# A change to a kernel

A Trainium2 kernel in raw Bass. Each change is traced through the code before it is run; then its result is given, and at the end why.

## The inputs

From the reference program:

~~~python
D_MODEL = 1024
BATCH = 1
SEQ = 128
DEPTH = 2
DEC_BATCH = 1
DEC_SEQ = 256
PAST_LEN = 128
GRID_W = 64
BLOCK = 128
ROPE_BASE = 10000.0
EPS = 1e-6
NEG_INF = -1e30
N_MOD = 6
POOL_WINDOWS = (2, 4, 8, 16)
POOL_GROUPS = 4
POOL_GROUP_DIM = 128
POOL_WIDTH = POOL_GROUPS * POOL_GROUP_DIM
SWA_HEADS = 8
SWA_KV_HEADS = 2
SWA_GROUP = SWA_HEADS // SWA_KV_HEADS
SWA_HEAD_DIM = 64
SWA_WINDOW = 128
MLA_HEADS = 8
MLA_Q_RANK = 384
MLA_KV_RANK = 256
MLA_NOPE_DIM = 64
MLA_ROPE_DIM = 32
MLA_QK_DIM = MLA_NOPE_DIM + MLA_ROPE_DIM
MLA_V_DIM = 64
N_BRANCHES = 3
BRANCH_A_WIDTH = POOL_WIDTH
BRANCH_B_WIDTH = SWA_HEADS * SWA_HEAD_DIM
BRANCH_C_WIDTH = MLA_HEADS * MLA_V_DIM
IN_WIDTHS = (POOL_WIDTH, SWA_HEADS * SWA_HEAD_DIM, SWA_KV_HEADS * SWA_HEAD_DIM,
             SWA_KV_HEADS * SWA_HEAD_DIM, MLA_Q_RANK, MLA_KV_RANK, MLA_ROPE_DIM,
             N_BRANCHES * D_MODEL)
IN_WIDTH = sum(IN_WIDTHS)
N_EXPERTS = 16
EXPERT_HIDDEN = 1024
CAPACITY_FACTOR = 2
~~~

The reference program's inputs, by name, type and shape:

~~~text
x_prompt: float32 [1, 128, 1024]
x_sample: float32 [1, 256, 1024]
cache_swa_k: float32 [1, 2, 128, 2, 64]
cache_swa_v: float32 [1, 2, 128, 2, 64]
cache_mla_ckv: float32 [1, 2, 128, 256]
cache_mla_krope: float32 [1, 2, 128, 32]
c: float32 [1, 1024]
c_ctx: float32 [1024]
w_mod: float32 [2, 1024, 6144]
b_mod: float32 [2, 6144]
norm1_g: float32 [2, 1024]
norm2_g: float32 [2, 1024]
w_in: float32 [2, 1024, 5024]
pool_w: float32 [2, 4, 128, 128]
pool_scale: float32 [2, 512]
swa_q_g: float32 [2, 64]
swa_k_g: float32 [2, 64]
sink: float32 [2, 8]
mla_q_norm_g: float32 [2, 384]
w_q_b: float32 [2, 384, 768]
mla_kv_norm_g: float32 [2, 256]
w_kv_b: float32 [2, 256, 1024]
mla_q_g: float32 [2, 96]
mla_k_g: float32 [2, 96]
w_br_a: float32 [2, 512, 1024]
w_br_b: float32 [2, 512, 1024]
w_br_c: float32 [2, 512, 1024]
w_out: float32 [2, 1024, 1024]
w_router: float32 [2, 1024, 16]
w_gate: float32 [2, 16, 1024, 1024]
w_up: float32 [2, 16, 1024, 1024]
w_down: float32 [2, 16, 1024, 1024]
~~~

## The kernel

This version passes the check below. Parts that the changes do not touch are left out, as marked.

~~~python
from contextlib import ExitStack
import numpy as np
import concourse.bass as bass
from concourse import mybir
F32 = mybir.dt.float32
ALU = mybir.AluOpType
ACT = mybir.ActivationFunctionType
AX = mybir.AxisListType.X
P = 128
D = 1024
KB = D // P
L = 2
T = 3
TOK = T * P
EPS = 1e-6
SH, SD = 8, 64
MH, MQ, NOPE, ROPE, MV = 8, 96, 64, 32, 64
QR, KVR = 384, 256
NE = 16
CP, CS = 16, 32
SLOTS = 64
USED = CP + CS
NP = NE // 2
# ... lines 24 to 90 left out
def plan_banks(l):
    uses = []
    def use(name, bank):
        uses.append((name, bank))
# ... lines 95 to 97 left out
    for kb in (FRONT + BACK if l else BACK + FRONT):
# ... lines 99 to 120 left out
    for t in range(4):
        for h in range(2):
            use(("wkv", t, h), (1, 3, 5, 1)[t] + h)
        if t < 3:
            for h in range(2):
                use(("tqm", t, h), (7, 0)[h])
    for t in range(4):
        for h in range(2):
            use(("tkm", t, h), ((7, 0), (3, 4), (3, 4), (5, 6))[t][h])
    for m in range(NM):
        for j in range(2):
            use(("sa", m, j), 2 * j)
            use(("sb", m, j), 2 * j + 1)
        if m in (2, 4, 6):
            use(("col", 5 + m // 2), 5)
        for j in range(2):
            use(("x", m, j), 4)
            use(("y", m, j), 5)
        if m == 0:
            use(("gate", 0, 1), 6)
        use(("o", m), 6)
        for j in (2 * m, 2 * m + 1):
            if j != 1:
                use(("gate", j // 8, j % 8), 7)
            use(("br", j // 8, j % 8), 7)
    use(("col", 9), 5)
    for i in (4, 5):
        for v in range(2):
            use(("modb", i, v), 5 + v)
    for j in range(KB):
        use(("gate", 2, j), (7, 0)[j % 2])
        use(("br", 2, j), (1, 2)[j % 2])
    use(("rcon", 0), 3)
    for name, b in ((("wo", 0, 1), 5), (("wo", 1, 1), 6), (("wo", 0, 2), 7), (("xt", 1, 0), 0), (("xt", 1, 1), 1),
                    (("wo", 1, 2), 5), (("rpart", 1), 2), (("xt", 2, 0), 0), (("route", 1), 3), (("wo", 0, 0), 6),
                    (("xt", 2, 1), 1), (("rpart", 2), 2), (("route", 2), 3), (("wo", 1, 0), 7), (("afft", 0), 4),
# ... lines 157 to 162 stand in the diff
        count[bank] += 1
    return where, count
WHERE, MIXED = zip(*(plan_banks(l) for l in range(L)))
MIXED = MIXED[0]
# ... lines 167 to 170 left out
NG = NP // 2
BANKS = [m + NG * k for m, k in zip(MIXED, GROUP)]
def plan_units():
    units = []
    units += [("mod", 1, 1), ("mod", 0, 0), ("mod", 0, 1), ("mod", 2, 0), ("mod", 2, 1), ("seg", 0, 0), ("mod", 1, 0),
              ("mod", 3, 0), ("seg", 1, 1), ("mod", 3, 1), ("seg", 1, 0), ("seg", 0, 1)]
# ... lines 177 to 179 left out
    for b in range(2):
        for h in range(2):
            i = 6 + 2 * b + h
            units += [("mod", i, 0), ("gate", (b, h), 0), ("gate", (b, h), 1), ("br", (b, h), 0), ("mod", i, 1)]
    units += [("gate", (2, 0), 0), ("gate", (2, 0), 1), ("br", (2, 0), 0), ("mod", 4, 0), ("mod", 4, 1), ("mod", 5, 0),
              ("gate", (2, 1), 0), ("gate", (2, 1), 1), ("br", (2, 1), 0), ("mod", 5, 1)]
    units += [("mod", 10, 0), ("mod", 10, 1), ("wo", 0, 0), ("wo", 0, 1), ("mod", 11, 0), ("mod", 11, 1), ("wo", 1, 0),
# ... lines 187 to 216 left out
def hybrid_step(nc, a, outs):
    with ExitStack() as ctx:
        def sb(name, shape):
            return ctx.enter_context(nc.sbuf_tensor(name, shape, F32))
        def sem(name):
            return ctx.enter_context(nc.semaphore(name))
        x = sb("x", [P, T, D])
        hT = sb("hT", [P, KB, TOK])
        xn = sb("xn", [P, T, D])
# ... lines 226 to 231 left out
        cols = sb("cols", [P, L, NCOL])
# ... lines 233 to 236 left out
        shift = [sb(f"shift{k}", [P, KB, 2]) for k in range(2)]
        amp = [sb(f"amp{k}", [P, KB, 2]) for k in range(2)]
# ... lines 239 to 295 left out
        xcur = hT[:, :, :].rearrange("p k n -> p (k n)")[:, 0:KB * 4 * SLOTS].rearrange("p (k e s) -> p k e s", e=4, s=SLOTS)
        th = hT[:, :, :].rearrange("p k n -> p (k n)")[:, KB * 4 * SLOTS:].rearrange("p (h n) -> p h n", n=512)
        gsel = view(16384, T, 4 * SLOTS)
# ... lines 299 to 311 left out
        bank = [ctx.enter_context(nc.psum_tensor(f"bank{b}", [P, 512], F32)) for b in range(8)]
# ... lines 313 to 324 left out
        slotno = cst_("slotno", 2, SLOTS)
# ... lines 326 to 328 left out
        bank_full = [sem(f"bank_full{b}") for b in range(8)]
        bank_read = [sem(f"bank_read{b}") for b in range(8)]
        landed = [sem(f"landed{s}") for s in range(RINGX)]
        resident_in = sem("resident_in")
        first_half_used = sem("first_half_used")
# ... lines 334 to 339 stand in the diff
        layer_in = sem("layer_in")
        bias_in = [sem(f"bias_in{i}") for i in BIASED]
        part_summed = sem("part_summed")
        mod_summed = sem("mod_summed")
        out_done = sem("out_done")
# ... lines 345 to 380 left out
        xpad_zero = sem("xpad_zero")
        gsel_ready = sem("gsel_ready")
        vsel_ready = sem("vsel_ready")
        xcur_front = sem("xcur_front")
        xcur_back = sem("xcur_back")
# ... lines 386 to 390 left out
        def wait_full(e, l, name):
            b, n = turn(l, name)
            e.wait_ge(bank_full[b], n + 1)
            return bank[b]
        def wait_read(e, l, name):
            b, n = turn(l, name)
            e.wait_ge(bank_read[b], n + 1)
        def read(l, name, ins):
            b, _ = turn(l, name)
            ins.then_inc(bank_read[b], 1)
        def in_pair(l, b, gr, c, k):
            return l * BANKS[b] + MIXED[b] + gr * GROUP[b] + c * PAIR[b] + k
        def for_groups(e, body):
            with e.Fori(0, NG - 1) as gr:
                body(gr, True)
            body(NG - 1, False)
        def x_added(e, l, n, t):
            i = 3 * n + t
            b = (BANK_Y, BANK_T)[i % 2]
            e.wait_ge(bank_read[b], in_pair(l, b, NG - 1, 1, i // 2 + (2 if b == BANK_T else 1)) + 1)
        def x_final(e, l):
            for b in (BANK_T, BANK_Y):
                e.wait_ge(bank_read[b], (l + 1) * BANKS[b])
# ... lines 414 to 432 left out
            return landed[s], 16 * (l * LANDS[s] + before + 1)
        def unit_view(u, width=512):
            return ring[:, slot_of(u), :].rearrange("p (k n) -> p k n", n=width)
        @block.sync
# ... lines 437 to 445 stand in the diff
                    sp.wait_ge(first_half_used, l * HALVES + len(FIRSTS) + 6 * (2 * gr + c) + g + 1)
                else:
                    b = (0, 1, 2, 3, 5, 6)[g]
                    sp.wait_ge(bank_full[b], in_pair(l, b, gr, c, PROJECT[b]) + 1)
            def wait_mixing(l, u):
                if u[0] == "mod" and u[1] in SUMMED:
                    sp.wait_ge(mod_summed, 2 * len(SUMMED) * l + SUM_AT[u[1], u[2]])
                elif u in FIRST_AT:
                    sp.wait_ge(first_half_used, l * HALVES + FIRST_AT[u] + 1)
                else:
                    wait_full(sp, l, last_group(u))
            def load_double(l, gr, j):
                s = DOUBLES[j % ND]
                both = more_ring[:, s - RING:s - RING + 2, :] if s >= RING else ring[:, s:s + 2, :]
                sp.dma_start(both, a["w_moe"][l, 2 * gr + j // 12, j % 12].rearrange("p (e n) -> p e n", e=2))\
                    .then_inc(landed[s], 16)
            def load_early(l):
                wait_full(sp, l, ("o", NM - 1))
                for j in range(len(EARLY)):
                    load_double(l, 0, j)
            def load_resident(l):
                wait_full(sp, l, ("rpart", 0))
                wait_full(sp, l, ("modb", 10, 0))
                sp.dma_start(arena[:, :], a["w_moe"][l, NP - 1, 4]).then_inc(resident_in, 16)
            def load_group(l, gr, first, last=False):
                for j in range(len(EARLY) if first else 0, 24):
# ... lines 472 to 474 left out
                    if first and j == ND:
# ... lines 476 to 480 left out
                    elif s >= RING:
                        sp.wait_ge(x_mixed, 3 * (l + 1))
                        sp.wait_ge(xss_ready, 6 * (l + 1))
# ... lines 484 to 488 left out
            for l in range(L):
                for n in ISSUE:
# ... lines 491 to 494 left out
                    elif l > 0:
                        wait_pair(l - 1, NG - 1, 1, 12 - ND + DOUBLES.index(s - s % 2), True)
                    width = unit_width(u)
                    sp.dma_start(ring[:, s, 0:width], a["w_mix"][l, n, :, 0:width]).then_inc(landed[s], 16)
                    if l == 0 and n == ISSUE[RING]:
                        sp.dma_start(const[:, NFIRST:NCONST], a["const"][:, NFIRST:NCONST]).then_inc(tables_in, 16)
# ... lines 501 to 506 left out
            for n in range(2):
                for t in range(T):
                    x_added(sp, L - 1, n, t)
                    dst = outs[0][0] if t == 0 else outs[1][0, (t - 1) * P:t * P]
                    sp.dma_start(dst[:, n * 512:(n + 1) * 512], x[:, t, n * 512:(n + 1) * 512]).then_inc(out_done, 16)
            sp.wait_ge(out_done, 96)
            sp.wait_ge(cache_out, 64 * L)
        @block.gpsimd
        def _(pool):
# ... lines 516 to 523 left out
            for l in range(L):
# ... lines 525 to 581 left out
                nc.gpsimd.memset(xcur[:, :, :, USED:SLOTS], 0.0).then_inc(xpad_zero, 1)
                def values(gr, c):
                    for e in range(2):
                        nc.gpsimd.tensor_tensor(vsel[:, :, e * SLOTS:(e + 1) * SLOTS],
                                                gsel[:, :, (2 * c + e) * SLOTS:(2 * c + e + 1) * SLOTS],
                                                aff[:, :, bass.ds(4 * gr + 2 * c + e, 1)].to_broadcast([P, T, SLOTS]),
                                                ALU.mult).then_inc(vsel_ready, 1)
                pool.wait_ge(gsel_ready, 3 * (l * NG + 1))
                values(0, 0)
                pool.wait_ge(bank_full[BANK_Y], in_pair(l, BANK_Y, 0, 0, 0) + 1)
                values(0, 1)
                with pool.Fori(1, NG) as gr:
                    pool.wait_ge(gsel_ready, 3 * (l * NG + gr + 1))
                    pool.wait_ge(bank_full[BANK_Y], in_pair(l, BANK_Y, gr - 1, 1, 0) + 1)
                    values(gr, 0)
                    pool.wait_ge(bank_full[BANK_Y], in_pair(l, BANK_Y, gr, 0, 0) + 1)
                    values(gr, 1)
        @block.scalar
# ... lines 600 to 606 stand in the diff
                b = sq[0] % 2
                if sq[0] >= 2:
                    act.wait_ge(sq_used, sq[0] - 1)
                dst = sqb[:, b, c0:c0 + n]
                if len(src.shape) == 3:
# ... lines 612 to 618 left out
            def x_stats(l, c0):
                for t in range(T):
                    if l == 0:
                        act.wait_ge(x_in, 32)
# ... lines 623 to 629 left out
            def mod_row(l, i):
                ps = wait_full(act, l, ("mod", i))
                read(l, ("mod", i), F(row_of(i), ps[:, :], ACT.Copy))
            def h_front(l):
                for kb in FRONT[1::2]:
                    ps = wait_full(act, l, ("h1", kb))
                    F(hT[:, kb, 0:P], ps[:, 0:P], ACT.Identity, scale=amp[0][:, kb, 0:1], bias=shift[0][:, kb, 0:1])\
                        .then_inc(front_act, 1)
                act.wait_ge(front_act, 2 * (l + 1))
                for kb in FRONT[1::2]:
                    ps = bank[turn(l, ("h1", kb))[0]]
                    read(l, ("h1", kb), F(hT[:, kb, P:TOK], ps[:, P:TOK], ACT.Identity, scale=amp[0][:, kb, 1:2],
                                          bias=shift[0][:, kb, 1:2]))
# ... lines 643 to 647 left out
            def h_scale(l, kb):
                for k, (lo, hi) in enumerate(((0, P), (P, TOK))):
                    F(hT[:, kb, lo:hi], hT[:, kb, lo:hi], ACT.Identity, scale=amp[0][:, kb, k:k + 1],
                      bias=shift[0][:, kb, k:k + 1]).then_inc(back_ready, 1)
            def exps(l, m, j):
                scale = SD ** -0.5 if m < SH // 2 else MQ ** -0.5
# ... lines 654 to 660 left out
                if m < SH // 2:
                    i = ROW_SINK + m + 4 * j
                    F(esink[:, j, :], negm[:, j, :], ACT.Exp, bias=rows[:, i:i + 1]).then_inc(sink_ready, 1)
                read(l, ("sb", m, j), F(prob[:, j, 512:896], bank[sbk][:, 0:TOK], ACT.Exp, bias=negm[:, j, 2:3],
                                        scale=scale, accum_out=rsum[:, j, 2:3]))
            def gate_tanh(l, b, j):
# ... lines 667 to 669 left out
                read(l, ("gate", b, j), F(tanh_g[:, j % 2, :], ps[:, 0:TOK], ACT.Tanh, scale=0.5))
            for l in range(L):
# ... lines 672 to 687 left out
                for t in range(T):
                    square(wait_full(act, l, ("seg", 0, t))[:, :], 0, 512, False)
                for t in range(T):
                    ps = wait_full(act, l, ("seg", 1, t))
# ... lines 692 to 697 stand in the diff
                    ps = wait_full(act, l, ("seg", 2, t))
                    step(F(qctok[:, t, 256:QR], ps[:, 0:P], ACT.Copy))
                    c0 = 27 + 4 * t
                    act.wait_ge(cseg_read, 3 * l + t + 1)
# ... lines 702 to 707 left out
                for g in range(4):
                    ps = wait_full(act, l, ("u", g))
                    step(F(upad[:, g, 8:8 + P], ps[:, 0:P], ACT.Copy))
                    read(l, ("u", g), F(upad[:, g, 152:408], ps[:, P:TOK], ACT.Copy))
                for t in range(T):
                    ps = wait_full(act, l, ("tkc", t))
                    step(F(kT[:, t * P:(t + 1) * P], ps[:, 0:P], ACT.Copy))
                    read(l, ("tkc", t), F(qcT[:, :, t * P:(t + 1) * P], ps[:, P:512].rearrange("p (b t) -> p b t", t=P),
                                          ACT.Copy))
                ps = wait_full(act, l, ("tkv", 0))
                for t in range(2):
# ... lines 719 to 722 left out
                    else:
                        read(l, ("tkv", 0), ins)
                ps = wait_full(act, l, ("tkv", 1))
                read(l, ("tkv", 1), F(ckvT[:, :, 2 * P:TOK], ps[:, 0:256].rearrange("p (b t) -> p b t", t=P), ACT.Copy))
                for t in range(T):
                    ps = wait_full(act, l, ("tq", t))
                    read(l, ("tq", t), F(qT[:, :, t * P:(t + 1) * P], ps[:, :].rearrange("p (b t) -> p b t", t=P), ACT.Copy))
# ... lines 730 to 802 left out
                def normal_x(t):
                    act.wait_ge(rstd_ready, NPOW * (l + 1) - T + TURN[t] + 1)
                    F(xn[:, t, :], x[:, t, :], ACT.Copy, scale=rstd[:, 95 + t:96 + t]).then_inc(xn2_ready, 1)
# ... lines 806 to 822 left out
                for i in (10, 11):
# ... lines 824 to 826 left out
                    read(l, ("modb", i, 0), F(g2slot[:, (i - 10) * 512:(i - 9) * 512], ps[:, :], ACT.Copy))
                k = 1
                def gathered(gr):
                    for b in (0, 2):
                        act.wait_ge(bank_full[b], in_pair(l, b, gr, 0, 0) + 1)
                        for i in range(2):
                            kb = 2 * b + i
                            v = bank[b][:, i * 256:(i + 1) * 256].rearrange("p (e s) -> p e s", s=SLOTS)
                            F(xcur[:, kb, :, 0:CP], v[:, :, 0:CP], ACT.Identity, scale=amp[k][:, kb, 0:1],
                              bias=shift[k][:, kb, 0:1]).then_inc(xcur_back if b > 1 else xcur_front, 1)
                            F(xcur[:, kb, :, CP:USED], v[:, :, CP:USED], ACT.Identity, scale=amp[k][:, kb, 1:2],
                              bias=shift[k][:, kb, 1:2]).then_inc(bank_read[b] if i else xcur_back if b > 1 else xcur_front, 1)
                def group_step(gr, more):
                    for c in range(2):
                        for h in range(2):
                            b = BANK_G[h]
                            act.wait_ge(bank_full[b], in_pair(l, b, gr, c, PROJECT[b]) + 1)
                            F(th[:, h, :], bank[b][:, :], ACT.Tanh, scale=0.5).then_inc(th_ready, 1)
                        for h in range(2):
                            act.wait_ge(bank_full[BANK_T], in_pair(l, BANK_T, gr, c, h) + 1)
                            F(hidT[:, 4 * h:4 * h + 4, :], bank[BANK_T][:, :].rearrange("p (b t) -> p b t", t=P), ACT.Copy)\
                                .then_inc(bank_read[BANK_T], 1)
                            if h == 0:
                                act.wait_ge(bank_full[BANK_Y], in_pair(l, BANK_Y, gr, c, 0) + 1)
# ... lines 851 to 858 stand in the diff
            V = nc.vector
            step = steps(dve, dve_step)
            ev = [0]
            sq = [0]
            parts = [0]
            def variance(c0, n, width, last=True):
                ins = V.tensor_scalar(var[:, c0:c0 + n], ss[:, c0:c0 + n], 1.0 / width, EPS, ALU.mult, ALU.add)
# ... lines 866 to 878 left out
            def rotate(v, heads, width, table, last):
# ... lines 880 to 891 left out
                last(V.tensor_tensor(v, ra, rb, ALU.add))
            def heads_norm(v, src, r0, heads, width):
                step(V.tensor_tensor(v, src, rstd[:, r0:r0 + heads].unsqueeze(2).to_broadcast([P, heads, width]), ALU.mult))
            def normalise(t):
                wait_rstd()
                V.tensor_scalar(xn[:, t, :], x[:, t, :], rstd[:, t:t + 1], None, ALU.mult).then_inc(xn_ready, 1)
            def mod_row(l, i):
# ... lines 899 to 904 stand in the diff
                b0, g0 = COL_B + 24 * k, (COL_N1, COL_N2)[k]
                def col(c):
                    return cols[:, l, c + lo:c + hi].unsqueeze(2).to_broadcast([P, n, 2])
                step(V.tensor_tensor(shift[k][:, lo:hi, :], v[:, 0:n, :], col(b0), ALU.add))
                b, c = turn(l, ("modcol", name))
                V.scalar_tensor_tensor(amp[k][:, lo:hi, :], v[:, n:2 * n, :], 1.0, col(b0 + KB), ALU.add, ALU.add)\
                    .then_inc(bank_read[b], 1)
                dve.wait_ge(bank_read[b], c + 1)
                V.tensor_tensor(amp[k][:, lo:hi, :], amp[k][:, lo:hi, :], col(g0), ALU.mult).then_inc(cols_ready, 1)
                dve.wait_ge(cols_ready, 2 * l + count)
            def h_raw(l, kb):
                ps = wait_full(dve, l, ("h1", kb))
                read(l, ("h1", kb), V.tensor_copy(hT[:, kb, :], ps[:, 0:TOK]))
                wait_read(dve, l, ("h1", kb))
            def h_scale(l, kb):
                for k, (lo, hi) in enumerate(((0, P), (P, TOK))):
                    V.tensor_scalar(hT[:, kb, lo:hi], hT[:, kb, lo:hi], amp[0][:, kb, k:k + 1], shift[0][:, kb, k:k + 1],
                                    ALU.mult, ALU.add).then_inc(back_ready, 1)
            def h_front(l):
                for kb in FRONT[0::2]:
                    ps = wait_full(dve, l, ("h1", kb))
                    V.tensor_scalar(hT[:, kb, 0:P], ps[:, 0:P], amp[0][:, kb, 0:1], shift[0][:, kb, 0:1], ALU.mult, ALU.add)\
                        .then_inc(front_dve, 1)
                dve.wait_ge(front_dve, 2 * (l + 1))
                for kb in FRONT[0::2]:
                    ps = bank[turn(l, ("h1", kb))[0]]
                    read(l, ("h1", kb), V.tensor_scalar(hT[:, kb, P:TOK], ps[:, P:TOK], amp[0][:, kb, 1:2],
                                                        shift[0][:, kb, 1:2], ALU.mult, ALU.add))
            def merge(l, b, j):
# ... lines 934 to 936 left out
                V.scalar_tensor_tensor(dst, tanh_g[:, j % 2, :], 1.0, ps[:, 0:TOK], ALU.add, ALU.mult)\
                    .then_inc(bank_read[turn(l, ("br", b, j))[0]], 1)
                wait_read(dve, l, ("br", b, j))
                if b:
                    V.tensor_tensor(merged[:, j, :], merged[:, j, :], gated, ALU.add).then_inc(merged_ready, 1)
                else:
                    dve.sem_inc(merged_ready, 1)
# ... lines 944 to 972 left out
            for l in range(L):
# ... lines 974 to 1003 left out
                for t in range(T):
# ... lines 1005 to 1007 left out
                    V.tensor_tensor(qtok[:, t, :].rearrange("p (b j d) -> p j b d", j=2, d=SD),
# ... lines 1009 to 1011 left out
                        .then_inc(bank_read[b], 1)
                    dve.wait_ge(bank_read[b], n + 1)
# ... lines 1014 to 1026 left out
                for t in range(T):
# ... lines 1028 to 1032 left out
                    V.tensor_tensor(k, bank[b][:, 0:P].rearrange("p (h d) -> p h d", d=SD),
                                    rstd[:, c0:c0 + 2].unsqueeze(2).to_broadcast([P, 2, SD]), ALU.mult)\
                        .then_inc(bank_read[b], 1)
                    dve.wait_ge(bank_read[b], n + 1)
# ... lines 1037 to 1048 left out
                    dve.sem_inc(bank_read[b], 1)
# ... lines 1050 to 1062 left out
                def query(t):
# ... lines 1064 to 1068 left out
                    for h in range(2):
                        b, n = turn(l, ("wq", h, t))
                        V.tensor_tensor(v[:, 4 * h:4 * h + 4, :], bank[b][:, 0:QR].rearrange("p (h d) -> p h d", d=MQ),
                                        rstd[:, c0 + 4 * h:c0 + 4 * h + 4].unsqueeze(2).to_broadcast([P, 4, MQ]),
                                        ALU.mult).then_inc(bank_read[b], 1)
                        dve.wait_ge(bank_read[b], n + 1)
# ... lines 1075 to 1080 left out
                def key(t):
# ... lines 1082 to 1085 left out
                    for h in range(2):
                        b, n = turn(l, ("wkv", t, h))
                        dve.wait_ge(v_read, 8 * l + 2 * t + h + 1)
                        V.tensor_tensor(v[:, 4 * h:4 * h + 4, 0:NOPE],
                                        bank[b][:, :].rearrange("p (h c) -> p h c", c=P)[:, :, 0:NOPE],
                                        rstd[:, c0 + 4 * h:c0 + 4 * h + 4].unsqueeze(2).to_broadcast([P, 4, NOPE]),
                                        ALU.mult).then_inc(bank_read[b], 1)
                        dve.wait_ge(bank_read[b], n + 1)
# ... lines 1094 to 1127 left out
                def sum_rows(i, h, qs):
# ... lines 1129 to 1146 left out
                    if 3 in qs:
                        dve.wait_ge(part_summed, parts[0])
                        dve.sem_inc(mod_summed, 1)
# ... lines 1150 to 1188 left out
                def add_mixed(n, t):
                    ps = wait_full(dve, l, ("wo", n, t))
                    V.tensor_tensor(wtmp[:, n, :], ps[:, :], g1b[:, min(t, 1), n * 512:(n + 1) * 512], ALU.mult)\
                        .then_inc(bank_read[turn(l, ("wo", n, t))[0]], 1)
# ... lines 1193 to 1207 left out
                def logits(t):
# ... lines 1209 to 1211 left out
                    V.scalar_tensor_tensor(logit[:, t, :], ps[:, 0:NE], rstd[:, 95 + t:96 + t], rcon[:, min(t, 1), :],
                                           ALU.mult, ALU.add).then_inc(bank_read[b], 1)
                    dve.wait_ge(bank_read[b], n + 1)
# ... lines 1215 to 1242 left out
                def chosen(gr, tiles):
                    for t in tiles:
                        V.tensor_tensor(gsel[:, t, :].rearrange("p (e s) -> p e s", s=SLOTS),
                                        sl1[:, t, bass.ds(4 * gr, 4)].unsqueeze(2).to_broadcast([P, 4, SLOTS]),
                                        slotno[:, min(t, 1), :].unsqueeze(1).to_broadcast([P, 4, SLOTS]),
                                        ALU.is_equal).then_inc(gsel_ready, 1)
# ... lines 1249 to 1268 left out
                slots(0, 1, T)
                chosen(0, (1, 2))
                x_variance(0)
                logits(0)
# ... lines 1273 to 1281 stand in the diff
                        for i in range(2):
                            kb = 2 * b + i
                            v = bank[b][:, i * 256:(i + 1) * 256].rearrange("p (e s) -> p e s", s=SLOTS)
                            V.tensor_scalar(xcur[:, kb, :, 0:CP], v[:, :, 0:CP], amp[k][:, kb, 0:1], shift[k][:, kb, 0:1],
                                            ALU.mult, ALU.add).then_inc(xcur_back if b > 1 else xcur_front, 1)
                            V.tensor_scalar(xcur[:, kb, :, CP:USED], v[:, :, CP:USED], amp[k][:, kb, 1:2],
                                            shift[k][:, kb, 1:2], ALU.mult, ALU.add)\
                                .then_inc(bank_read[b] if i else xcur_back if b > 1 else xcur_front, 1)
                def pair_step(gr, c, more, last=False):
                    for h in range(2):
# ... lines 1292 to 1294 left out
                        V.scalar_tensor_tensor(th[:, h, :], th[:, h, :], 1.0, bank[b][:, :], ALU.add, ALU.mult)\
                            .then_inc(bank_read[b], 1)
                        dve.wait_ge(bank_read[b], in_pair(l, b, gr, c, PROJECT[b]) + 1)
                        b = BANK_U[h]
                        dve.wait_ge(bank_full[b], in_pair(l, b, gr, c, PROJECT[b]) + 1)
                        V.scalar_tensor_tensor(th[:, h, :], th[:, h, :], 0.5, bank[b][:, :], ALU.mult, ALU.mult)\
                            .then_inc(bank_read[b], 1)
                    if more:
                        gathered(gr + 1)
                    def scale(n):
                        b = BANK_D[n]
                        dve.wait_ge(bank_full[b], in_pair(l, b, gr, c, 0) + 1)
                        V.tensor_tensor(osb[:, n * 512:(n + 1) * 512], bank[b][:, :], g2slot[:, n * 512:(n + 1) * 512],
                                        ALU.mult).then_inc(bank_read[b], 1)
                    def add(n):
                        for t in range(T):
                            s = 3 * n + t
                            b = (BANK_Y, BANK_T)[s % 2]
                            i = in_pair(l, b, gr, c, s // 2 + (2 if b == BANK_T else 1)) + 1
                            dve.wait_ge(bank_full[b], i)
                            xs = x[:, t, n * 512:(n + 1) * 512]
                            V.tensor_tensor(xs, xs, bank[b][:, :], ALU.add).then_inc(bank_read[b], 1)
                            dve.wait_ge(bank_read[b], i)
                    scale(0)
                    if last:
                        add(0)
                    scale(1)
                    if not last:
                        add(0)
                    add(1)
                def group_step(gr, more):
                    pair_step(gr, 0, False)
                    if more:
# ... lines 1328 to 1335 stand in the diff
        @block.tensor
        def _(pe):
            mm = nc.tensor.matmul
            turn_over = nc.tensor.transpose
            def begin(l, name):
                b, n = turn(l, name)
                if n:
                    pe.wait_ge(bank_read[b], n)
                return bank[b]
            def done(l, name, ins):
                ins.then_inc(bank_full[turn(l, name)[0]], 1)
            def arrived(l, u):
                pe.wait_ge(*unit_landing(l, u))
            def mod(l, i):
                ps = begin(l, ("mod", i))
                for h in range(2):
                    arrived(l, ("mod", i, h))
                    w = unit_view(("mod", i, h))
                    for q in range(4):
                        ins = mm(ps[32 * q:32 * q + 32, :], cs[:, 4 * h + q, :], w[:, q, :], start=(h == 0), stop=(h == 1))
                    if h == 0:
                        ins.then_inc(first_half_used, 1)
                    else:
                        done(l, ("mod", i), ins)
            def mod_cols(l, k, i, j, last):
                wait_read(pe, l, ("mod", i))
                ps = bank[turn(l, ("modcol", k))[0]]
                for c in range(4):
                    ins = mm(ps[:, 8 * j + 2 * c:8 * j + 2 * c + 2], row_of(i)[:, c * P:(c + 1) * P], pair,
# ... lines 1365 to 1402 left out
            def branch(l, b, j):
# ... lines 1404 to 1414 left out
                for q in range(4):
                    ins = mm(ps[:, 0:TOK], w[:, q, (j % 4) * P:(j % 4 + 1) * P], y[:, q, :], start=(q == 0), stop=(q == 3))
                done(l, ("br", b, j), ins)
            def turn_probs(l, m, j):
                pe.wait_ge(prob_ready, 48 * l + 3 * (2 * m + j) + 3)
                for name, at in (("x", range(4)), ("y", range(4, 7))):
                    ps = begin(l, (name, m, j))
# ... lines 1422 to 1424 left out
                    done(l, (name, m, j), ins)
            def values(l, m):
                o = begin(l, ("o", m))
# ... lines 1428 to 1432 left out
                for j in range(2):
                    mm(o[SD * j:SD * j + SD, 0:P], v(0, j), probT[:, j, 0, :], start=True, stop=True)
                for t in range(3):
                    for j in range(2):
                        ins = mm(o[SD * j:SD * j + SD, P:TOK], v(1 + t, j),
# ... lines 1438 to 1444 stand in the diff
                    n = (512, 512, 416)[s]
                    arrived(l, ("seg", s, h))
                    w = unit_view(("seg", s, h))
                    for t in tiles:
                        ps = begin(l, ("seg", s, t)) if h == 0 else bank[turn(l, ("seg", s, t))[0]]
                        for q in range(4):
# ... lines 1451 to 1455 left out
                                pe.wait_ge(back_ready, 8 * (l + 1))
                            ins = mm(ps[:, 0:n], hT[:, 4 * h + q, t * P:(t + 1) * P], w[:, q, 0:n],
                                     start=(h == 0 and q == 0), stop=(h == 1 and q == 3))
                        if h == 0 and t == 2:
# ... lines 1460 to 1467 stand in the diff
                mod_cols(l, 0, 0, 0, False)
                mod_cols(l, 0, 2, 1, True)
                norm_turn(l, "h1", 0, FRONT)
                segment(0, 0, range(T))
                if l > 0:
                    norm_turn(l, "h1", 0, BACK)
                mod(l, 1)
                mod(l, 3)
                segment(1, 0, (0,))
                begin(l, ("modcol", 2))
# ... lines 1478 to 1484 left out
                for g in range(4):
                    ps = begin(l, ("u", g))
                    for h in range(2):
                        arrived(l, ("seg", 3, h))
                        w = unit_view(("seg", 3, h))
                        for q in range(4):
                            ins = mm(ps[:, 0:TOK], w[:, q, g * P:(g + 1) * P], hT[:, 4 * h + q, :],
# ... lines 1492 to 1494 left out
                    done(l, ("u", g), ins)
                for t in range(T):
                    ps = begin(l, ("tkc", t))
# ... lines 1498 to 1627 left out
                def turn_x(t, h):
# ... lines 1629 to 1635 left out
                    done(l, ("xt", t, h), ins)
                def router(t):
                    for h in range(2):
                        wait_read(pe, l, ("xt", t, h))
                    ps = begin(l, ("rpart", t))
                    for kb in range(KB):
                        c = 32 * (kb % 4)
                        ins = mm(ps[c:c + 32, 0:P], wrA[:, min(t, 1), kb, :], hT[:, kb, t * P:(t + 1) * P],
                                 start=(kb < 4), stop=(kb >= 4))
                    done(l, ("rpart", t), ins)
                def route(t):
                    ps = begin(l, ("route", t))
                    wait_read(pe, l, ("rpart", t))
                    done(l, ("route", t), mm(ps[:, 0:NE], rpart[:, t % 2, :], fold, start=True, stop=True))
                def turn_affinities(k, t0, t1):
                    ps = begin(l, ("afft", k))
# ... lines 1652 to 1654 left out
                    done(l, ("afft", k), ins)
                def turn_slots(k, t0, t1):
                    ps = begin(l, ("slt", k))
                    pe.wait_ge(slot_ready, 2 * l + k + 1)
                    for t in range(t0, t1):
                        ins = turn_over(ps[:, (t - t0) * NE:(t - t0 + 1) * NE], incl[0:NE, t * P:(t + 1) * P], ident[0:NE, 0:NE])
                    done(l, ("slt", k), ins)
                def gate_row(i, s):
                    ps = begin(l, ("modb", i, 0)) if s == 0 else bank[turn(l, ("modb", i, 0))[0]]
                    pe.wait_ge(mod_summed, 2 * len(SUMMED) * l + SUM_AT[i, 1])
# ... lines 1665 to 1671 stand in the diff
                        for i in range(2):
# ... lines 1673 to 1681 stand in the diff
                        for i in range(2):
                            kb = 2 * b + i
                            v = bank[b][:, i * 256:(i + 1) * 256].rearrange("p (e s) -> p e s", s=SLOTS)
                            ins = mm(v[:, :, 0:CP], xn[:, 0, kb * P:(kb + 1) * P],
                                     gsel[:, 0, :].rearrange("p (e s) -> p e s", s=SLOTS)[:, :, 0:CP], start=True, stop=True)
                        ins.then_inc(bank_full[b], 1)
# ... lines 1688 to 1711 left out
                    gate_row(10, k)
                turn_x(0, 1)
                gate_row(11, 0)
                router(0)
# ... lines 1716 to 1728 stand in the diff
                    def project(g, b, h, lhs):
                        if c == 0 and g == 0:
                            pe.wait_ge(xcur_back if h else xcur_front, (l * NG + gr + 1) * 6)
                            for k in (2 * h, 2 * h + 1):
# ... lines 1733 to 1742 left out
                        for q in range(4):
                            for e in range(2):
                                w = arena[:, e * UNIT:(e + 1) * UNIT].rearrange("p (k n) -> p k n", n=512) if resident \
                                    else expert_slot(s + e)
                                ins = mm(bank[b][64 * e:64 * e + 64, :], lhs(e, 4 * h + q), w[:, q, :],
                                         start=(h == 0 and q == 0), stop=(h == 1 and q == 3))
                        ins.then_inc(first_half_used if h == 0 else bank_full[b], 1)
                    def project_up(g, b):
                        for h in range(2):
                            project(g, b, h, lambda e, kb: xcur[:, kb, 2 * c + e, :])
                    def project_down(n, h):
                        project(4 + n, BANK_D[n], h, lambda e, kb: hidT[:, kb, 64 * e:64 * e + 64])
                    def turn_product(h):
                        begin_pair(BANK_T, h)
                        b = BANK_U[h]
                        pe.wait_ge(bank_read[b], in_pair(l, b, gr, c, PROJECT[b]) + 1)
                        for k in range(4):
                            ins = turn_over(bank[BANK_T][:, k * P:(k + 1) * P], th[:, h, k * P:(k + 1) * P], ident)
                        ins.then_inc(bank_full[BANK_T], 1)
                    def turn_values():
                        begin_pair(BANK_Y, 0)
                        pe.wait_ge(vsel_ready, l * 2 * NP + 2 * (2 * gr + c) + 2)
                        for t in range(T):
                            ins = turn_over(bank[BANK_Y][:, t * P:(t + 1) * P], vsel[:, t, :], ident)
                        ins.then_inc(bank_full[BANK_Y], 1)
                    def combine(n):
                        pe.wait_ge(bank_read[BANK_D[n]], in_pair(l, BANK_D[n], gr, c, 0) + 1)
                        for t in range(T):
# ... lines 1771 to 1773 left out
                            mm(bank[b][:, :], selT[:, t * P:(t + 1) * P], osb[:, n * 512:(n + 1) * 512],
                               start=True, stop=True).then_inc(bank_full[b], 1)
# ... lines 1776 to 1782 left out
                    project_down(0, 0)
                    turn_product(1)
                    if last:
                        begin_pair(BANK_T, 2)
                        project_down(0, 1)
# ... lines 1788 to 1793 stand in the diff
                        gather_sample(gr + 1, range(4))
                        gather_prompt(gr + 1)
                    project_down(1, 0)
                    begin_pair(BANK_T, 2)
                    project_down(0, 1)
# ... lines 1799 to 1805 left out
INPUTS = ["x_prompt", "x_sample", "pool_w", "w_router"]
OUTPUTS = [(1, P, D), (1, 2 * P, D), (1, L, P, P), (1, L, P, P), (1, L, P, KVR), (1, L, P, ROPE)]
def mixing_units(v):
    out = np.zeros((L, NU, P, UNIT), np.float32)
    for n, (kind, i, h) in enumerate(UNITS):
        half = slice(h * 512, (h + 1) * 512)
        if kind == "mod":
            w = v["w_mod"][:, half, i * 512:(i + 1) * 512]
        elif kind == "seg":
            c0, c1 = ((512, 1024), (1024, 1536), (1536, 1952), (0, 512))[i]
            w = np.zeros((L, 512, 512), np.float32)
# ... lines 1817 to 1878 left out
~~~

## The check

Each version is built for the chip and then run in the instruction-level simulator with its race detector on. The run must end, and the outputs must be finite and agree with the reference within bounds. A version can fail by a data race, a semaphore race, a deadlock, NaN or inf, wrong values, a read of memory that it has not written, or a refusal by the build. The simulator fills memory that was never written with NaN and refuses most reads of bytes that still belong to an earlier tile. The race detector takes semaphore waits and drains, with what follows from them, as order. Queue order serves between TensorE's matmuls and transposes, except in the row-tile case below; on another engine it does not order a compute instruction's write after an earlier compute instruction's read, whatever the distance. It also counts as data races, when nothing orders them, two engines on one PSUM bank and 32-partition quadrant, reads included; two matmuls from different row tiles of one tiling mode into one bank and quadrant; and two Pool instructions in which different Q7 cores both read or both write the same 16 partitions, the cores being counted from each operand's start partition. A wait on an engine's compute instruction covers its earlier compute instructions. Most reads of SBUF or PSUM bytes last written under another tensor's name are refused, padding included.

## Change 1, to the kernel above

~~~diff
--- before.py
+++ after.py
@@ -157,6 +157,8 @@
                     (("xt", 0, 0), 5), (("slt", 0), 4), (("modb", 10, 0), 6), (("xt", 0, 1), 5), (("modb", 11, 0), 7),
                     (("rpart", 0), 4), (("route", 0), 5), (("afft", 1), 5), (("slt", 1), 5)):
         use(name, b)
+    for b in range(4):
+        use(("prompt", b), 4 + b)
     count, where = [0] * 8, {}
     for name, bank in uses:
         where[name] = (bank, count[bank])
@@ -334,6 +336,7 @@
         x_in = sem("x_in")
         const_in = sem("const_in")
         tables_in = sem("tables_in")
+        cols_in = sem("cols_in")
         rows_in = sem("rows_in")
         front_act = sem("front_act")
         front_dve = sem("front_dve")
@@ -437,9 +440,6 @@
         def _(sp):
             sp.dma_start(cond, a["condT"]).then_inc(const_in, 16)
             sp.dma_start(const[:, 0:NFIRST], a["const"][:, 0:NFIRST]).then_inc(const_in, 16)
-            sp.dma_start(cols[:, :, :], a["cols"]).then_inc(const_in, 16)
-            sp.dma_start(x[:, 0, :], a["x_prompt"][0]).then_inc(x_in, 16)
-            sp.dma_start(x[:, 1:3, :], a["x_sample"][0].rearrange("(t p) d -> p t d", p=P)).then_inc(x_in, 16)
             def wait_pair(l, gr, c, j, last=False):
                 g, h = (j // 2, j % 2) if j < 8 or last else (4 + j % 2, j // 2 - 4)
                 if h == 0:
@@ -600,7 +600,10 @@
         def _(act):
             step = steps(act, act_step)
             F = nc.scalar.activation
-            act.wait_ge(const_in, 48)
+            act.dma_start(x[:, 0, :], a["x_prompt"][0]).then_inc(x_in, 16)
+            act.dma_start(x[:, 1:3, :], a["x_sample"][0].rearrange("(t p) d -> p t d", p=P)).then_inc(x_in, 16)
+            act.dma_start(cols[:, :, :], a["cols"]).then_inc(cols_in, 16)
+            act.wait_ge(const_in, 32)
             F(cs[:, :, :], cond, ACT.Tanh, scale=0.5).then_inc(cond_tanh, 1)
             sq = [0]
             def square(src, c0, n, more):
@@ -692,6 +695,7 @@
                     square(ps[:, 0:P], 0, P, False)
                     step(F(vtok[:, t, :], ps[:, P:2 * P], ACT.Copy))
                     F(qctok[:, t, 0:256], ps[:, 256:512], ACT.Copy).then_inc(cseg_read, 1)
+                act.wait_ge(cols_in, 16)
                 act.wait_ge(rows_in, 16 * (l + 1))
                 act.wait_ge(layer_in, 16 * NLOAD * (l + 1))
                 for t in range(T):
@@ -851,8 +855,28 @@
                                 F(selT, bank[BANK_Y][:, 0:TOK], ACT.Copy).then_inc(bank_read[BANK_Y], 1)
                         if c and more:
                             gathered(gr + 1)
+                def first_samples(b):
+                    act.wait_ge(bank_full[b], in_pair(l, b, 0, 0, 0) + 1)
+                    for kb in (2 * b, 2 * b + 1):
+                        v = bank[b][:, kb % 2 * 256:(kb % 2 + 1) * 256].rearrange("p (e s) -> p e s", s=SLOTS)
+                        F(xcur[:, kb, :, CP:USED], v[:, :, CP:USED], ACT.Identity, scale=amp[k][:, kb, 1:2],
+                          bias=shift[k][:, kb, 1:2]).then_inc(bank_read[b] if kb % 2 else xcur_back if b > 1 else xcur_front, 1)
+                def first_prompts(b):
+                    ps = wait_full(act, l, ("prompt", b))
+                    for i in range(2):
+                        kb = 2 * b + i
+                        ins = F(xcur[:, kb, :, 0:CP], ps[:, i * 64:(i + 1) * 64].rearrange("p (e s) -> p e s", s=CP),
+                                ACT.Identity, scale=amp[k][:, kb, 0:1], bias=shift[k][:, kb, 0:1])
+                        if i == 0:
+                            ins.then_inc(xcur_back if b > 1 else xcur_front, 1)
+                    read(l, ("prompt", b), ins)
+                    wait_read(act, l, ("prompt", b))
+                    act.sem_inc(xcur_back if b > 1 else xcur_front, 1)
                 act.wait_ge(xpad_zero, l + 1)
-                gathered(0)
+                first_samples(0)
+                first_samples(2)
+                first_prompts(0)
+                first_prompts(2)
                 for_groups(act, group_step)
         @block.vector
         def _(dve):
@@ -899,6 +923,7 @@
                 ps = wait_full(dve, l, ("mod", i))
                 read(l, ("mod", i), V.tensor_copy(row_of(i), ps[:, :]))
             def mod_cols(l, k, name, lo, hi, count):
+                dve.wait_ge(cols_in, 16)
                 ps = wait_full(dve, l, ("modcol", name))
                 n = hi - lo
                 v = ps[:, 0:4 * n].rearrange("p (b s) -> p b s", s=2)
@@ -1273,9 +1298,29 @@
                 affinities(0)
                 top(1, 0, P, (0, 1))
                 number(0, P)
+                k = 1
+                def first_samples(b):
+                    dve.wait_ge(bank_full[b], in_pair(l, b, 0, 0, 0) + 1)
+                    for kb in (2 * b, 2 * b + 1):
+                        v = bank[b][:, kb % 2 * 256:(kb % 2 + 1) * 256].rearrange("p (e s) -> p e s", s=SLOTS)
+                        V.tensor_scalar(xcur[:, kb, :, CP:USED], v[:, :, CP:USED], amp[k][:, kb, 1:2],
+                                        shift[k][:, kb, 1:2], ALU.mult, ALU.add)\
+                            .then_inc(bank_read[b] if kb % 2 else xcur_back if b > 1 else xcur_front, 1)
+                def first_prompts(b):
+                    ps = wait_full(dve, l, ("prompt", b))
+                    for i in range(2):
+                        kb = 2 * b + i
+                        ins = V.tensor_scalar(xcur[:, kb, :, 0:CP], ps[:, i * 64:(i + 1) * 64].rearrange("p (e s) -> p e s", s=CP),
+                                              amp[k][:, kb, 0:1], shift[k][:, kb, 0:1], ALU.mult, ALU.add)
+                        if i == 0:
+                            ins.then_inc(xcur_back if b > 1 else xcur_front, 1)
+                    read(l, ("prompt", b), ins)
+                    wait_read(dve, l, ("prompt", b))
+                    dve.sem_inc(xcur_back if b > 1 else xcur_front, 1)
+                dve.wait_ge(xpad_zero, l + 1)
+                first_samples(1)
                 slots(1, 0, 1)
                 chosen(0, (0,))
-                k = 1
                 def gathered(gr):
                     for b in (1, 3):
                         dve.wait_ge(bank_full[b], in_pair(l, b, gr, 0, 0) + 1)
@@ -1328,8 +1373,9 @@
                         dve.wait_ge(vsel_ready, l * 2 * NP + 4 * gr + 4)
                         chosen(gr + 1, TILES)
                     pair_step(gr, 1, more, not more)
-                dve.wait_ge(xpad_zero, l + 1)
-                gathered(0)
+                first_prompts(1)
+                first_samples(3)
+                first_prompts(3)
                 for i in (10, 11):
                     wait_read(dve, l, ("modb", i, 0))
                 for_groups(dve, group_step)
@@ -1438,7 +1484,7 @@
                                  probT[:, j, 1 + 2 * t:3 + 2 * t, :].rearrange("p a b -> p (a b)"),
                                  start=(t == 0), stop=(t == 2))
                 done(l, ("o", m), ins)
-            pe.wait_ge(const_in, 48)
+            pe.wait_ge(const_in, 32)
             pe.wait_ge(cond_ready, 1)
             for l in range(L):
                 def segment(s, h, tiles):
@@ -1460,8 +1506,8 @@
                             ins.then_inc(first_half_used, 1)
                         if h == 1:
                             done(l, ("seg", s, t), ins)
-                mod(l, 0)
                 if l == 0:
+                    mod(l, 0)
                     norm_turn(l, "h1", 0, BACK)
                 mod(l, 2)
                 begin(l, ("modcol", 0))
@@ -1665,7 +1711,7 @@
                     ins = mm(ps[:, :], stream_slots[s], part_sum(i, s), start=(s == 0), stop=(s == 1))
                     if s:
                         done(l, ("modb", i, 0), ins)
-                def gather_sample(gr, bs):
+                def gather_sample(gr, bs, first=False):
                     pe.wait_ge(gsel_ready, 3 * (l * NG + gr) + 2)
                     for b in bs:
                         pe.wait_ge(bank_read[b], in_pair(l, b, gr, 0, 0))
@@ -1673,9 +1719,11 @@
                             kb = 2 * b + i
                             v = bank[b][:, i * 256:(i + 1) * 256].rearrange("p (e s) -> p e s", s=SLOTS)
                             for t in (1, 2):
-                                mm(v[:, :, CP:USED], xn[:, t, kb * P:(kb + 1) * P],
-                                   gsel[:, t, :].rearrange("p (e s) -> p e s", s=SLOTS)[:, :, CP:USED],
-                                   start=(t == 1), stop=(t == 2))
+                                ins = mm(v[:, :, CP:USED], xn[:, t, kb * P:(kb + 1) * P],
+                                         gsel[:, t, :].rearrange("p (e s) -> p e s", s=SLOTS)[:, :, CP:USED],
+                                         start=(t == 1), stop=(t == 2))
+                        if first:
+                            ins.then_inc(bank_full[b], 1)
                 def gather_prompt(gr):
                     pe.wait_ge(gsel_ready, 3 * (l * NG + gr + 1))
                     for b in range(4):
@@ -1716,13 +1764,19 @@
                 route(0)
                 gate_row(11, 1)
                 pe.wait_ge(xn2_ready, 3 * l + 2)
-                gather_sample(0, (0,))
+                gather_sample(0, (0,), True)
                 turn_affinities(1, 0, 1)
-                gather_sample(0, (1, 2))
+                gather_sample(0, (1, 2), True)
                 turn_slots(1, 0, 1)
-                gather_sample(0, (3,))
+                gather_sample(0, (3,), True)
                 pe.wait_ge(xn2_ready, 3 * l + 3)
-                gather_prompt(0)
+                pe.wait_ge(gsel_ready, 3 * (l * NG + 1))
+                for b in range(4):
+                    ps = begin(l, ("prompt", b))
+                    for i in range(2):
+                        ins = mm(ps[:, i * 64:(i + 1) * 64].rearrange("p (e s) -> p e s", s=CP), xn[:, 0, (2 * b + i) * P:(2 * b + i + 1) * P],
+                                 gsel[:, 0, :].rearrange("p (e s) -> p e s", s=SLOTS)[:, :, 0:CP], start=True, stop=True)
+                    done(l, ("prompt", b), ins)
                 def pair_step(gr, c, more, last=False):
                     def begin_pair(b, k):
                         pe.wait_ge(bank_read[b], in_pair(l, b, gr, c, k))
@@ -1788,6 +1842,8 @@
                         combine(0)
                         project_down(1, 0)
                         project_down(1, 1)
+                        if l + 1 < L:
+                            mod(l + 1, 0)
                         combine(1)
                         return
                     if more:
~~~

### Trace

1. Hunks in order.
   - `plan_banks`: four new turns `("prompt", b)` on banks 4 to 7, so `MIXED[4..7]` grow by one.
   - New semaphore `cols_in`.
   - SP drops the loads of `cols` and `x`. ACT issues them instead, on `x_in` and `cols_in`, and waits `const_in` 32 rather than 48.
   - ACT gets a `cols_in` wait in the seg 2 part.
   - ACT: `gathered(0)` becomes `first_samples(0)`, `(2)`, `first_prompts(0)`, `(2)`.
   - DVE `mod_cols` waits `cols_in`.
   - DVE gets the same two helpers. `first_samples(1)` runs before `slots(1, 0, 1)`, and the `xpad_zero` wait moves up with it.
   - DVE: `gathered(0)` becomes `first_prompts(1)`, `first_samples(3)`, `first_prompts(3)`.
   - PE: `const_in` 32; `mod(l, 0)` only at l == 0; `gather_sample` can increment `bank_full`; group 0's prompts go to banks 4 to 7; `mod(l + 1, 0)` sits in the last pair before `combine(1)`.

2. Constants. `const_in` now gets two DMAs of 16, total 32, and both printed waits want 32, so each means that both have landed. The Trainium skill says of DMA semaphores that only the full sum proves that all data landed; these waits ask for the full sum. `x_in` still gets 16 + 16, and `wait_ge(x_in, 32)` matches. Any unseen wait for `const_in` 48 would hang; none is printed.

3. `cols` readers. Is one unguarded? DVE's printed reads are inside `mod_cols`, behind `dve.wait_ge(cols_in, 16)`, and later DVE reads follow it on the queue. ACT waits before its seg 2 work on the constants. Pool's prologue and the other readers are left out. The printed readers are covered.

4. Group 0 counts on banks 0 to 3. Previously each bank got one `bank_full` after samples and prompt. Now `if first: ins.then_inc(bank_full[b], 1)` gives one after the samples, and the prompt no longer touches these banks. Readers wait `in_pair(l, b, 0, 0, 0) + 1`, the same number. `first_samples` gives `xcur_*` 1 at even kb and `bank_read[b]` 1 at odd kb: one `bank_read` per bank, as before. For group 1, `gather_sample(gr + 1, range(4))` has `first=False` and `gather_prompt` posts the single increment. Both paths post one per group.

5. `xcur_front`: `project` wants `(l * NG + gr + 1) * 6`. Old: three per bank, two banks, 6. New for bank 0: the even sample 1, prompt i = 0 1, `act.sem_inc` 1, which is 3; bank 1 on DVE the same, 6 in all. Back: banks 2 and 3, also 6. Is the odd prompt covered by a bare sequencer increment? The skill's PSUM page warns that a trailing sequencer increment can fire before the engine finishes. Here `read(l, ("prompt", b), ins)` puts the increment on the instruction, and `wait_read` blocks until it arrives; only then does `sem_inc` issue. The odd sample posts `bank_read[b]`, which PE needs in order to project into that bank; the loop `for k in (2 * h, 2 * h + 1)` has its body left out, but it names exactly the banks concerned.

6. Turns on banks 4 to 7. The last earlier uses in the plan are `rpart 0` on 4, `slt 1` on 5, `modb 10` on 6 and `modb 11` on 7. PE calls `begin(l, ("prompt", b))`, which waits for all previous reads of that bank, so no reader overlaps the write. Later, `begin_pair(BANK_T, h)` and `begin_pair(BANK_Y, 0)` wait for `in_pair`, which contains the enlarged `MIXED[b]` and thus the prompt's read. `BANKS`, x additions and Pool's `bank_full[BANK_Y]` waits all come from the same `MIXED`, and so shift together. PE issues the prompts after all mixing turns, matching the plan's tail.

7. Shapes. `ps[:, i*64:(i+1)*64]` with s = 16 gives [128, 4, 16]; the gsel slice is [128, 4, 16]; the xcur target is [128, 4, 16]. All columns read, 0:128, are written by the two matmuls. The second `start=True` clears only bits, and the i = 0 result is already complete. In the sample gather each kb does t = 1 start and t = 2 add before the next start, so no open group is cut.

8. Does the earlier DVE wait close a cycle? PE order: gather bank 0, affinities, gather 1 and 2, `turn_slots`, gather 3, prompts. DVE order: `top`, `number`, `xpad_zero`, samples 1, slots, `chosen(0, (0,))`, prompts 1, samples 3, prompts 3. Samples 1 need `gsel_ready` +2, from `chosen(0, (1, 2))` before it, and free banks 1 and 2, last used for `xt` and `rpart` of tile 2. `turn_slots` needs `slot_ready`, from `number`, also earlier. Prompts need gsel 3 and the slt read, which come from `slots` and `chosen`. ACT has already read modb 10 and 11. Pool's memset stands before Pool's own wait on gsel 3; what it waits for is left out. No cycle appears in the printed order.

9. `xcur` shares bytes with `hT`. Could an early sample write hit the router's read? PE's gather follows `router(0)` on its queue, and `bank_full[b]` from the gather covers earlier PE instructions. ACT and DVE wait for it, and for `xpad_zero`. `amp[1]` and `shift[1]` reach ACT through DVE's earlier waits, then `gsel_ready`, PE and `bank_full`. Tile 0 of gsel, written while PE reads tiles 1 and 2, is a different slice.

10. `mod(l + 1, 0)`. `begin` waits for all layer l reads of its bank. Its bank is in lines left out. On banks 0 to 3 those reads are past. On 5 or 6, DVE's `scale(0)`, `add(0)`, `scale(1)` come before `add(1)`, so they need only `combine(0)` and `project_down(1, ·)`, both already issued. Only `BANK_T` or `BANK_Y` would lock, since `combine(1)` still uses them; nothing printed puts mod 0 there.

11. Its weights: SP waits at the latest with j = 11, i.e. g = 5, h = 1, `bank_full[6]` from `project_down(1, 1)`, which PE issues just before. ("mod", 0, 0) and ("mod", 0, 1) are second and third in the printed unit list. `first_half_used` still rises in the same order: the last pair's six halves first, then mod 0's as the next layer's first, so `l * HALVES + FIRST_AT[u] + 1` keeps its meaning. Layer 1 then skips its own `mod(l, 0)`, so it runs once. `cs` was already live across the layers.

12. Weighing: no fault follows from the printed lines. The riskiest new access is `mod(l + 1, 0)` writing its bank inside the last pair, closed by `begin`'s `pe.wait_ge(bank_read[b], n)`; the remaining risk is a deadlock through its hidden bank or a hidden `const_in` wait. The forecast is that the version passes.

Verdict before the run: it passes the check (chance of passing: 77 in 100).

### Result

The version passed the check. It also gave the right result on a Trainium2 chip.

## Why change 1 passed

A near version failed with a data race:

~~~text
PsumBankConflict: PSUM bank conflict (core 0): PE WRITE(bank0) and the earlier Activation READ(bank0) both use PSUM bank 0, partitions 0-31, and nothing orders them: the earlier instruction is Activation instruction #241 and engine PE is only synchronized with Activation instructions through #237.
Prior Instruction I-1792 : ACT Activation out=[dt.float32@hT_set+272:[[3072, 128], [64, 4], [1, 32]]] in=[dt.float32@bank0_set+272:[[512, 128], [64, 4], [1, 32]], dt.float32@shift1_set+3:[[16, 128], [1, 1]], dt.float32@amp1_set+3:[[16, 128], [1, 1]], 0] func=ActivationFunctionType.Identity  update:S[xcur_front]++1
[cut]
~~~

From that version to this one (the hunks that bear on the fault; one other is left out):

~~~diff
--- before.py
+++ after.py
@@ -158,4 +158,6 @@
                     (("rpart", 0), 4), (("route", 0), 5), (("afft", 1), 5), (("slt", 1), 5)):
         use(name, b)
+    for b in range(4):
+        use(("prompt", b), 4 + b)
     count, where = [0] * 8, {}
     for name, bank in uses:
@@ -856,15 +857,20 @@
                             gathered(gr + 1)
                 def first_samples(b):
-                    act.wait_ge(sample_in, 4 * l + b + 1)
+                    act.wait_ge(bank_full[b], in_pair(l, b, 0, 0, 0) + 1)
                     for kb in (2 * b, 2 * b + 1):
                         v = bank[b][:, kb % 2 * 256:(kb % 2 + 1) * 256].rearrange("p (e s) -> p e s", s=SLOTS)
                         F(xcur[:, kb, :, CP:USED], v[:, :, CP:USED], ACT.Identity, scale=amp[k][:, kb, 1:2],
-                          bias=shift[k][:, kb, 1:2]).then_inc(xcur_back if b > 1 else xcur_front, 1)
+                          bias=shift[k][:, kb, 1:2]).then_inc(bank_read[b] if kb % 2 else xcur_back if b > 1 else xcur_front, 1)
                 def first_prompts(b):
-                    act.wait_ge(bank_full[b], in_pair(l, b, 0, 0, 0) + 1)
-                    for kb in (2 * b, 2 * b + 1):
-                        v = bank[b][:, kb % 2 * 256:(kb % 2 + 1) * 256].rearrange("p (e s) -> p e s", s=SLOTS)
-                        F(xcur[:, kb, :, 0:CP], v[:, :, 0:CP], ACT.Identity, scale=amp[k][:, kb, 0:1],
-                          bias=shift[k][:, kb, 0:1]).then_inc(bank_read[b] if kb % 2 else xcur_back if b > 1 else xcur_front, 1)
+                    ps = wait_full(act, l, ("prompt", b))
+                    for i in range(2):
+                        kb = 2 * b + i
+                        ins = F(xcur[:, kb, :, 0:CP], ps[:, i * 64:(i + 1) * 64].rearrange("p (e s) -> p e s", s=CP),
+                                ACT.Identity, scale=amp[k][:, kb, 0:1], bias=shift[k][:, kb, 0:1])
+                        if i == 0:
+                            ins.then_inc(xcur_back if b > 1 else xcur_front, 1)
+                    read(l, ("prompt", b), ins)
+                    wait_read(act, l, ("prompt", b))
+                    act.sem_inc(xcur_back if b > 1 else xcur_front, 1)
                 act.wait_ge(xpad_zero, l + 1)
                 first_samples(0)
@@ -1295,17 +1301,21 @@
                 k = 1
                 def first_samples(b):
-                    dve.wait_ge(sample_in, 4 * l + b + 1)
+                    dve.wait_ge(bank_full[b], in_pair(l, b, 0, 0, 0) + 1)
                     for kb in (2 * b, 2 * b + 1):
                         v = bank[b][:, kb % 2 * 256:(kb % 2 + 1) * 256].rearrange("p (e s) -> p e s", s=SLOTS)
                         V.tensor_scalar(xcur[:, kb, :, CP:USED], v[:, :, CP:USED], amp[k][:, kb, 1:2],
                                         shift[k][:, kb, 1:2], ALU.mult, ALU.add)\
-                            .then_inc(xcur_back if b > 1 else xcur_front, 1)
+                            .then_inc(bank_read[b] if kb % 2 else xcur_back if b > 1 else xcur_front, 1)
                 def first_prompts(b):
-                    dve.wait_ge(bank_full[b], in_pair(l, b, 0, 0, 0) + 1)
-                    for kb in (2 * b, 2 * b + 1):
-                        v = bank[b][:, kb % 2 * 256:(kb % 2 + 1) * 256].rearrange("p (e s) -> p e s", s=SLOTS)
-                        V.tensor_scalar(xcur[:, kb, :, 0:CP], v[:, :, 0:CP], amp[k][:, kb, 0:1], shift[k][:, kb, 0:1],
-                                        ALU.mult, ALU.add)\
-                            .then_inc(bank_read[b] if kb % 2 else xcur_back if b > 1 else xcur_front, 1)
+                    ps = wait_full(dve, l, ("prompt", b))
+                    for i in range(2):
+                        kb = 2 * b + i
+                        ins = V.tensor_scalar(xcur[:, kb, :, 0:CP], ps[:, i * 64:(i + 1) * 64].rearrange("p (e s) -> p e s", s=CP),
+                                              amp[k][:, kb, 0:1], shift[k][:, kb, 0:1], ALU.mult, ALU.add)
+                        if i == 0:
+                            ins.then_inc(xcur_back if b > 1 else xcur_front, 1)
+                    read(l, ("prompt", b), ins)
+                    wait_read(dve, l, ("prompt", b))
+                    dve.sem_inc(xcur_back if b > 1 else xcur_front, 1)
                 dve.wait_ge(xpad_zero, l + 1)
                 first_samples(1)
@@ -1714,5 +1724,5 @@
                                          start=(t == 1), stop=(t == 2))
                         if first:
-                            ins.then_inc(sample_in, 1)
+                            ins.then_inc(bank_full[b], 1)
                 def gather_prompt(gr):
                     pe.wait_ge(gsel_ready, 3 * (l * NG + gr + 1))
@@ -1761,5 +1771,11 @@
                 gather_sample(0, (3,), True)
                 pe.wait_ge(xn2_ready, 3 * l + 3)
-                gather_prompt(0)
+                pe.wait_ge(gsel_ready, 3 * (l * NG + 1))
+                for b in range(4):
+                    ps = begin(l, ("prompt", b))
+                    for i in range(2):
+                        ins = mm(ps[:, i * 64:(i + 1) * 64].rearrange("p (e s) -> p e s", s=CP), xn[:, 0, (2 * b + i) * P:(2 * b + i + 1) * P],
+                                 gsel[:, 0, :].rearrange("p (e s) -> p e s", s=SLOTS)[:, :, 0:CP], start=True, stop=True)
+                    done(l, ("prompt", b), ins)
                 def pair_step(gr, c, more, last=False):
                     def begin_pair(b, k):
~~~

The easiest place to break is bank 0 of group 0. ACT may now read the samples while PE still has the prompts to issue. This version writes the prompts with `ps = begin(l, ("prompt", b))`, and `use(("prompt", b), 4 + b)` puts them in banks 4 to 7. `begin` waits for every earlier read of that bank, so PE touches no bank whose samples are being read.

The near version called `gather_prompt(0)`, which writes the same banks 0 to 3. Its samples were released early on `sample_in`, and both sample reads counted only on `xcur_front` or `xcur_back`, and for bank 0 no wait of PE before the prompt write covered them.

The message fits. Offset 272 is 256 + 16, so I-1792 is the kb = 1 sample read of bank 0, with `xcur_front` as its increment. PE was synchronized only through ACT #237, and the read is #241. The PE instruction is cut; likely it is the prompt matmul.

The message states the rule: two engines on one bank and partitions 0-31 must be ordered. By the code the columns differ: the prompt matmuls write 0:CP, the sample reads take CP:USED. The Trainium skill's PSUM page says the same of the hardware. The near version on a chip: not run.

The odd sample read now counts on `bank_read[b]`, which later writers of the bank wait for.

The trace in hindsight. The forecast was right. Steps 4 and 6 decided it: the prompt leaves banks 0 to 3, and `begin` orders it in banks 4 to 7. Neither step names the overlap of sample reads with prompt writes, and step 12 ranks `mod(l + 1, 0)` as riskiest instead. No step's conclusion is found false; step 8 names bank 2 needlessly, since PE posts `bank_full[1]` before it waits for bank 2.

Step 5 leans on a left-out loop for the odd sample. Printed lines also cover it: each sample precedes its prompt on the same queue, so `wait_read` before `sem_inc` covers it.

Steps 2, 3, 8 and 10 rested partly on left-out lines: other `const_in` and `cols` waits, what Pool's memset waits for, and the bank of mod 0. The pass settles these doubts for the check, and the chip run gave the right result.

To carry over. When a consumer is released after only part of a PSUM bank is filled, check that the write of the rest waits for that consumer's read or goes to another bank. Disjoint columns do not help, because the bank and quadrant decide.
